# A change to a kernel

A Trainium2 kernel in Tile. Each change is traced through the code before it is run; then its result is given, and at the end why.

## The inputs

From the reference program:

~~~python
D_MODEL = 1024
BATCH = 1
SEQ = 1024
DEPTH = 1
DEC_BATCH = 1
DEC_SEQ = 512
PAST_LEN = 128
HEAD_DIM = 64
A_HEADS = D_MODEL // 128
A_KV_HEADS = 2
A_GROUP = A_HEADS // A_KV_HEADS
B_HEADS = D_MODEL // 128
D_FF = 4 * D_MODEL
GRID_W = 64
Q_BLOCK = 128
NA_WIN_ROWS = 8
NA_WIN_COLS = 16
ROPE_THETA = 10000.0
AXIS_ROPE_DIM = HEAD_DIM // 2
EPS = 1e-6
NEG_INF = -1e30
A_Q_W = A_HEADS * HEAD_DIM
A_KV_W = A_KV_HEADS * HEAD_DIM
B_W = B_HEADS * HEAD_DIM
W_IN_SPLITS = (A_Q_W, A_KV_W, A_KV_W, B_W, B_W, B_W, D_MODEL, D_MODEL)
W_IN_COLS = sum(W_IN_SPLITS)
kernel_name = "gated_gqa_axialrope_natten_encoder"
_drawn_inputs = setup_inputs
def setup_inputs(seed: int = 0) -> dict:
    key = jax.random.key(seed)
    ks = jax.random.split(key, 16)
    f32 = jnp.float32
    nrm = lambda k, shape, s: jax.random.normal(k, shape, f32) * s
    return {
        "x_prompt": nrm(ks[0], (BATCH, SEQ, D_MODEL), 1.0),
        "x_sample": nrm(ks[1], (DEC_BATCH, DEC_SEQ, D_MODEL), 1.0),
        "norm_mix_g": 1.0 + nrm(ks[2], (DEPTH, D_MODEL), 0.02),
        "w_in": nrm(ks[3], (DEPTH, D_MODEL, W_IN_COLS), D_MODEL ** -0.5),
        "a_q_norm_g": 1.0 + nrm(ks[4], (DEPTH, HEAD_DIM), 0.02),
        "a_k_norm_g": 1.0 + nrm(ks[5], (DEPTH, HEAD_DIM), 0.02),
        "b_rel_pos_bias": nrm(ks[6], (DEPTH, B_HEADS, 2 * NA_WIN_ROWS - 1, 2 * NA_WIN_COLS - 1), 0.1),
        "w_proj_a": nrm(ks[7], (DEPTH, A_Q_W, D_MODEL), A_Q_W ** -0.5),
        "w_proj_b": nrm(ks[8], (DEPTH, B_W, D_MODEL), B_W ** -0.5),
        "w_out": nrm(ks[9], (DEPTH, D_MODEL, D_MODEL), D_MODEL ** -0.5),
        "norm_mlp_g": 1.0 + nrm(ks[10], (DEPTH, D_MODEL), 0.02),
        "w_mlp_up": nrm(ks[11], (DEPTH, D_MODEL, D_FF), D_MODEL ** -0.5),
        "w_mlp_down": nrm(ks[12], (DEPTH, D_FF, D_MODEL), D_FF ** -0.5),
        "norm_final_g": 1.0 + nrm(ks[13], (D_MODEL,), 0.02),
    }
def setup_inputs(seed=0):
    import zlib
    import numpy as np
    out = dict(_drawn_inputs(seed))
    spreads = {}
    factors = {'norm_mix_g': 8.0,
     'a_q_norm_g': 8.0,
     'a_k_norm_g': 8.0,
     'b_rel_pos_bias': 6.806,
     'norm_mlp_g': 9.531,
     'norm_final_g': 7.466}
    for name, (base, spread) in spreads.items():
        noise = np.random.default_rng([zlib.crc32(name.encode()), seed]).standard_normal(out[name].shape)
        drawn = base * np.exp(spread * noise) if base else spread * noise
        out[name] = __import__('jax').numpy.asarray(drawn.astype(out[name].dtype))
    for name, factor in factors.items():
        out[name] = (out[name] * factor).astype(out[name].dtype)
    return out
~~~

## The kernel

This version passes the check below. Parts that the changes do not touch are left out, as marked.

~~~python
from contextlib import ExitStack
from functools import partial
import numpy as np
import concourse.bass as bass
import concourse.tile as tile
from concourse import mybir
from concourse.masks import make_identity
from concourse._compat import with_exitstack
F32 = mybir.dt.float32
F32R = mybir.dt.float32r
BF16 = mybir.dt.bfloat16
F16 = mybir.dt.float16
AF = mybir.ActivationFunctionType
ALU = mybir.AluOpType
AX = mybir.AxisListType
P = 128
D = 1024
NC8 = D // P
HD = 64
# ... lines 20 to 24 left out
VTOP = 60000.0
# ... lines 26 to 45 left out
class Fill:
    def __init__(self):
        self.work = []
    def add(self, gen):
# ... lines 50 to 61 left out
def encoder(ctx: ExitStack, tc: tile.TileContext, xs, outs, w):
    nc = tc.nc
    dram = ctx.enter_context(tc.tile_pool(name="dram", bufs=1, space=bass.MemoryType.DRAM))
    cst = ctx.enter_context(tc.tile_pool(name="cst", bufs=1))
    sml = ctx.enter_context(tc.tile_pool(name="sml", bufs=8))
    mix = ctx.enter_context(ExitStack())
    edge = ctx.enter_context(tc.tile_pool(name="edge", bufs=1, side="right"))
    edge_t = edge.tile([P, 24], F32, name="edge_t")
    nc.vector.memset(edge_t, 0.0)
    right = ctx.enter_context(ExitStack())
    s8r = right.enter_context(tc.tile_pool(name="s8r", bufs=NRIGHT, side="right"))
    rawp = mix.enter_context(tc.tile_pool(name="rawp", bufs=3))
    sgp = mix.enter_context(tc.tile_pool(name="sgp", bufs=2))
# ... lines 75 to 80 stand in the diff
        pbig.clear()
        pbig[n] = bigs.enter_context(tc.tile_pool(name=f"pbig{n}", bufs=4 // n, space=bass.MemoryType.PSUM))
    set_bigs(2)
    hd = dram.tile([NTOK, D], F32, name="hd")
    hnd = dram.tile([NTOK, D], F32, name="hnd")
    def phase(name, bufs=2):
        return tc.tile_pool(name=name, bufs=bufs, reuse_waits="tile")
    def slot(shape, dt, name, left=False):
        return (s8l if left else s8r).tile(shape, dt, tag="s8", name=name)
    def slot_left(shape, dt, name):
        return slot(shape, dt, name, True)
    def mm(name):
        return pmm.tile([P, 512], F32, tag="mm", name=name)
# ... lines 94 to 99 left out
    mhalf = cst.tile([P, 8], F32, name="mhalf")
    svs = cst.tile([P, 40], F32, name="svs")
    nc.vector.memset(mhalf, -0.5)
# ... lines 103 to 106 left out
    CW = 16.0 / VTOP**2
    ones = sc[:, 192 : 192 + P]
    def take_weight_scale(pt, q, by, inv):
        nc.vector.tensor_scalar(q, pt, 1e-36, None, op0=ALU.max)
        nc.gpsimd.tensor_tensor(by, q, mhalf[:, 0:1], op=ALU.pow)
        nc.gpsimd.tensor_scalar(inv, q, by, 1.0, op0=ALU.mult, op1=ALU.mult)
    def all_rows(pt, ones, cols, pin=False):
        for i, c in enumerate(cols):
            op = nc.tensor.matmul(pt, ones, c, start=(i == 0), stop=(i == len(cols) - 1))
            if pin:
                tc.keep_in_program_order(op)
    def up_raw(raw, fb, i):
        return nc.sync.dma_start(
            raw,
            w["w_mlp_up"][0][i * 512 : (i + 1) * 512, fb * FB : (fb + 1) * FB].rearrange("(k p) c -> p k c", p=P),
        )
    def first_scales():
        nc.gpsimd.memset(svs[:, 14:15], -1.0)
        for fb in range(3):
            for i in range(2):
                raw = rawp.tile([P, 1024], F32, tag="raw", name=f"rawt{fb}_{i}")
# ... lines 128 to 131 left out
        for fb in range(3):
            yield
            pt = mm(f"fs{fb}")[:, 0:1]
# ... lines 135 to 137 left out
    def row_bcast(dst, src, n, rep=1):
        return nc.sync.dma_start(dst, bass.AP(tensor=src.tensor, offset=src.offset, ap=[[0, P], [0, rep], [1, n]]))
    def setup_tables():
        gq = sgp.tile([P, 512], F32, tag="sg", name="gq", bufs=2)[:, 0:HD].rearrange("p (o d) -> p o d", o=1)
# ... lines 142 to 149 left out
        g8 = sgp.tile([P, 512], F32, tag="sg", name="g8", bufs=2)[0:NC8, 0:P]
        nc.scalar.dma_start(g8, bass.AP(tensor=src.tensor, offset=src.offset, ap=[[P, NC8], [1, P]]))
        ones = sgp.tile([P, 512], F32, tag="sg", name="ones", bufs=2)[0:1, 0:P]
        tc.keep_in_program_order(nc.vector.memset(ones, 1.0))
        return row, g8, ones
    def first_norm(xt, gb, row, g8, ones, pool, nm):
        warm_up(6)
        pt = big("grow")
# ... lines 158 to 165 left out
        tc.keep_in_program_order(nc.scalar.activation(xn, xt, AF.Square, accum_out=ss[:, 0:1]))
# ... lines 167 to 180 left out
    def warm_up(n):
        pt = big("warm")
        for i in range(n):
            nc.tensor.transpose(pt[:, i % 8 * P : (i % 8 + 1) * P], ident, ident)
    def value_scales(pool):
        gc = pool.tile([P, 8], F32, tag="gc", name="gc", bufs=1)
        src = w["norm_mix_g"]
# ... lines 188 to 193 left out
        def load(b):
            off, nh, kb = blocks[b]
            ncol = P if nh == 2 else 256
            raw = rawp.tile([P, 1024], F32, tag="raw", name=f"rawvs{b}")
# ... lines 198 to 205 left out
        for b, (off, nh, kb) in enumerate(blocks):
            rv = raws[b]
            dst = top[:, 0:2, :] if nh == 2 else top[:, 2 + b // 3, kb * 4 : kb * 4 + 4]
            nc.vector.tensor_reduce(
                dst.rearrange("p h k -> p k h") if nh == 2 else dst,
                rv.rearrange("p k (h d) -> p k h d", d=HD) if nh == 2 else rv,
                axis=AX.X,
# ... lines 213 to 222 left out
        nc.vector.tensor_reduce(svs[:, 8:12], top, axis=AX.X, op=ALU.add)
        yield
        pt = mm("vs")[:, 0:4]
        nc.tensor.matmul(pt, ones, svs[:, 8:12], start=True, stop=True)
        nc.vector.tensor_scalar(svs[:, 4:8], pt, 1e-30, None, op0=ALU.add)
        nc.vector.reciprocal(svs[:, 0:4], svs[:, 4:8])
        nc.vector.tensor_scalar(svs[:, 4:8], svs[:, 4:8], 1.0 / PSC, None, op0=ALU.mult)
    pads = []
    def load_pad():
        pad = sgp.tile([P, 512], F32, tag="sg", name="pad", bufs=2)[0:24, :].rearrange("p (h c) -> p h c", h=8)
# ... lines 233 to 241 left out
    def rstd(ss, n, width, name, pin=False):
        m = sml.tile([P, 8], F32, tag="ms", name=f"ms_{name}")
        op = nc.vector.tensor_scalar(m[:, :n], ss, 1.0 / width, EPS, op0=ALU.mult, op1=ALU.add)
        if pin:
            tc.keep_in_program_order(op)
        r = sml.tile([P, 8], F32, tag="rs", name=f"rs_{name}")
        nc.gpsimd.tensor_tensor(r[:, :n], m[:, :n], mhalf[:, :n], op=ALU.pow)
        return r
    def split(hi, lo, src, pin=False):
        op = nc.scalar.activation(hi, src, AF.Copy)
        if pin:
            tc.keep_in_program_order(op)
        n = src.shape[1]
        cut = [0, n // 2, n] if n % 2 == 0 else [0, n]
        for a, b in zip(cut, cut[1:]):
# ... lines 257 to 262 stand in the diff
            if pin:
                tc.keep_in_program_order(op)
    def warm_table(func, after, nm):
# ... lines 266 to 273 stand in the diff
        res = []
        v = src.rearrange("(k p) c -> p k c", p=P)
        hi = lo = None
        for k0 in range(0, nk, kp):
            kn = min(kp, nk - k0)
            raw = rawp.tile([P, 1024], F32, tag="raw", name=f"raw_{name}_{k0}")
            rv = raw.rearrange("p (k c) -> p k c", c=ncol)[:, :kn, :]
            op = nc.sync.dma_start(rv, v[:, k0 : k0 + kn, off : off + ncol])
            if pin:
# ... lines 283 to 297 stand in the diff
                hold.append(cut)
            for i in range(kn):
                res.append((hi[:, kk + i, :], lo[:, kk + i, :]))
        return res
    pending = []
    def flush(pin=False):
        while pending:
            op = pending.pop(0)()
            if pin:
                tc.keep_in_program_order(op)
    def norm_load(x, tt, pool, nm, bufs=2, pin=False):
        xt = pool.tile([P, D], F32, tag="xt", name=f"xt{nm}", bufs=bufs)
        op = nc.sync.dma_start(xt, x[tt * P : (tt + 1) * P, :])
        if pin:
            tc.keep_in_program_order(op)
        return xt
    def norm_tile(src, gb, pool, nm, tag="xn", bufs=2, pin=False, between=None):
        xn = pool.tile([P, D], F32, tag=tag, name=f"xn{nm}", bufs=bufs)
        ss = sml.tile([P, 8], F32, tag="ss", name=f"ss{nm}")
        op = nc.scalar.activation(xn, src, AF.Square, accum_out=ss[:, 0:1])
        if pin:
            tc.keep_in_program_order(op)
        r = rstd(ss[:, 0:1], 1, D, nm, pin)
        if between is not None:
            between()
        op = nc.vector.scalar_tensor_tensor(xn, src, r[:, 0:1], gb, op0=ALU.mult, op1=ALU.mult)
        if pin:
            tc.keep_in_program_order(op)
        return xn
    def norm_to(xn, src, gb, nm):
        ss = sml.tile([P, 8], F32, tag="ss", name=f"ss{nm}")
        nc.scalar.activation(xn, src, AF.Square, accum_out=ss[:, 0:1])
# ... lines 330 to 332 left out
    def transpose_tile(xn, dest, j, nm, pin=False, between=()):
        pt = big(f"pt{nm}")
        for c in range(NC8):
            nc.tensor.transpose(pt[:, c * P : (c + 1) * P], xn[:, c * P : (c + 1) * P], ident)
        view = [
            (
                pt[:, q * 512 : (q + 1) * 512].rearrange("p (c t) -> p c t", t=P),
# ... lines 340 to 344 left out
        for src, hi, lo in view:
# ... lines 346 to 348 left out
        for i, (src, hi, lo) in enumerate(view):
# ... lines 350 to 358 left out
    def open_bb():
        bbs.append(ctx.enter_context(tc.tile_pool(name="bb", bufs=7, side="right", reuse_waits="tile")))
# ... lines 361 to 368 left out
    def pair_t(nm, j, tiles, B, banks, tmp):
# ... lines 370 to 382 left out
        def lo(i, src, eng=nc.vector):
# ... lines 384 to 405 left out
    class Trunk:
# ... lines 407 to 418 left out
        def stat(self, tt, pool, xt, pin=False, xn=None):
# ... lines 420 to 427 left out
        def scale(self, st, gb):
# ... lines 429 to 438 left out
        def p0_first(self, xn, gcol, between):
            hi, lo = self.xhl[0] = new_hl(f"x{self.N}_0", (True, self.NB == 1))
# ... lines 441 to 460 left out
    def run(tr, nxt, first):
        N, x, T, NT, NB = tr.N, tr.x, tr.T, tr.NT, tr.NB
# ... lines 463 to 465 left out
        ND = 4 if NB == 2 else 0
        NP = NT - ND
# ... lines 468 to 472 left out
        def gate(goff, dst, c0=0, c1=NC8):
            nxt_w = load_cols(win, goff + c0 * P, P, f"g{N}_{goff}_{c0}")
            yield
            for c in range(c0, c1):
                wg = nxt_w
                held = []
                if c + 1 < c1:
                    nxt_w = load_cols(win, goff + (c + 1) * P, P, f"g{N}_{goff}_{c + 1}", hold=held)
                for tb in range(NB):
# ... lines 482 to 490 left out
                    sg = sgp.tile([P, 512], F32, tag="sg", name=f"sg{nm}", bufs=2)
# ... lines 492 to 494 left out
        def finish_o(o, n, dst, pool, nm, inv=None):
# ... lines 496 to 501 left out
                b = sgp.tile([P, 512], F32, tag="sg", name=f"ot_{nm}", bufs=2)[0:HD, :]
# ... lines 503 to 510 left out
                raw = rawp.tile([P, 1024], F32, tag="raw", name=f"rawq{N}_{g}_{kb}")
# ... lines 512 to 519 left out
            raw = rawp.tile([P, 1024], F32, tag="raw", name=f"rawkv{N}_{g}")
# ... lines 521 to 529 left out
        def load_v(g, alloc, pin=False, hold=None):
# ... lines 531 to 535 left out
        for g in range(2):
            with phase(f"phR{N}_{g}") as ph:
# ... lines 538 to 564 left out
                        raw = rawp.tile([P, 1024], F32, tag="raw", name=f"rawq{N}_{g}_{kb}")
# ... lines 566 to 575 left out
                    raw = rawp.tile([P, 1024], F32, tag="raw", name=f"rawkv{N}_{g}")
# ... lines 577 to 690 left out
                for tt in range(NT):
# ... lines 692 to 743 left out
                    def rotate(tt, nm, z, zq, r, rt, pin):
# ... lines 745 to 755 left out
                        if ND:
                            if tt >= NP:
                                hi, lo = vpl[:, tt - NP, 0, :], vpl[:, tt - NP, 1, :]
                            else:
                                hi, lo = vhl[:, tt, 0:HD], vhl[:, tt, HD:P]
                            sv = svs[:, g : g + 1]
# ... lines 762 to 820 left out
            with phase(f"phA{N}_{g}") as ph:
                units = [(h, qb) for h in range(4) for qb in range(NB)]
                PP, PT = {}, {}
                inv = svs[:, 4 + g : 5 + g] if ND else None
                def s_tile(u, j):
# ... lines 826 to 836 left out
                    p = ph.tile([P, T], F32, tag="P", name=f"p{nm}", bufs=2 if ND else 8)
# ... lines 838 to 848 left out
                    hl = ph.tile([P, 2, ND * P], F16, tag="H", name=f"hl{nm}", bufs=2)
# ... lines 850 to 861 left out
                def turn(u, kc):
                    h, qb = u
                    pt = mm(f"pT{N}_{g}_{h}_{qb}_{kc}")
                    k0 = kc * P
# ... lines 866 to 869 left out
                    lo = ph.tile([P, 512], F32R, tag="ptl", name=f"ptl{N}_{g}_{h}_{qb}_{kc}", bufs=nb)
# ... lines 871 to 890 left out
                for j in range(4):
                    s_tile(units[0], j)
                    fill.pull(3 if ND else 2)
                queue = []
                for ui, u in enumerate(units):
                    h, qb = u
                    if first:
# ... lines 898 to 900 left out
                        if g == 0 and ui == 2:
                            early["v"] = load_v(1, slot)
                    nxt_u = units[ui + 1] if ui + 1 < len(units) else None
                    sdone, tn, dn = 0, 0, NP
                    for i in range(NT):
                        if ND:
# ... lines 907 to 909 left out
                        if turns and not (ND and i == 0):
                            queue.append((u, i if not ND else tn, turn(u, i if not ND else tn)))
                            tn += 1
                        for _ in range(scores if nxt_u is not None else 0):
                            s_tile(nxt_u, sdone)
                            sdone += 1
                        fill.pull(1 if NB == 1 or i % 4 < 3 else 0)
                        if ND and i == 0:
                            queue.append((u, 0, turn(u, 0)))
                            tn = 1
                        if vals is None:
                            if len(queue) > 2:
                                pv(*queue.pop(0))
                            continue
# ... lines 924 to 927 left out
                            dn += 1
                fill.drain()
                for item in queue:
                    pv(*item)
# ... lines 932 to 949 stand in the diff
                    hold.append(cut)
# ... lines 951 to 965 stand in the diff
                    p_ = mm(f"ppa{N}_{c}_{tb}")
                    cs = slice(tb * 512, tb * 512 + 512)
                    za = pool.tile([P, 512], F32, tag="za", name=f"za{N}_{c}_{tb}", bufs=2)
                    nc.sync.dma_start(za, zg[0][c * P : (c + 1) * P, cs])
                    for k in range(4):
                        mm3(p_, wp[k][0], wp[k][1], oA[k][:, 0, cs], oA[k][:, 1, cs], k == 0, k == 3)
                        if k < 3:
                            yield
                    nc.vector.scalar_tensor_tensor(
# ... lines 975 to 980 stand in the diff
        nq = rows * 16
        set_bigs(1)
        with phase(f"phB{N}") as ph:
            JN = 3 - halves
# ... lines 985 to 987 left out
            def prep(h):
# ... lines 989 to 991 left out
                v = slot([P, 4, rows // 4, P], F32R if JN == 2 else F16, f"vs{N}_{h}")
# ... lines 993 to 1001 left out
            def load_qk(pr, hold=None):
                return (
                    load_cols(win, 768 + pr * P, P, f"bq{N}_{pr}", hold=hold),
                    load_cols(win, 1280 + pr * P, P, f"bk{N}_{pr}", hold=hold),
                )
            def qkproj(pr, wqk, dest):
                wq, wk = wqk
                qT = slot([P, 2, T], F32R, f"qB{N}_{pr}")
                kT = [slot([P, 2, T], F32R, f"kB{N}_{pr}_{e}") for e in range(2)]
                dest[pr] = (qT, kT)
                for tb in range(NB):
                    cs = slice(tb * 512, tb * 512 + 512)
                    pq = mm(f"pqb{N}_{pr}_{tb}")
# ... lines 1015 to 1055 left out
            def s_unit(u):
                h, js = u
                p = ph.tile([P, 2, nkey], F32, tag="pb", name=f"pb{N}_{h}_{js[0]}", bufs=2)
# ... lines 1059 to 1061 left out
                for x, (j, hf) in enumerate((j, hf) for j in js for hf in range(halves)):
# ... lines 1063 to 1086 left out
                    nc.vector.tensor_tensor_reduce(
                        out=sb, in0=so, in1=bm, op0=ALU.add, op1=ALU.min, scale=-1.0, scalar=3e38,
                        accum_out=nm_[:, x : x + 1],
# ... lines 1090 to 1118 left out
            def t_unit(u):
# ... lines 1120 to 1124 left out
                hl = ph.tile([P, 4, 2, 1, P], F32R, tag="bh", name=f"bh{nm}", bufs=2)
                pt = mm(f"ptb{nm}")
# ... lines 1127 to 1135 left out
            def v_unit(u):
                h, js = u
                nm = f"{N}_{h}_{js[0]}"
                hl = PT.pop(u)
                o = mm(f"ob{nm}")
                if halves == 2:
                    ov = o.rearrange("p (i h q) -> p i h q", i=2, h=2)
                    seq = [
                        (ov[:, :, a:b, :], kc, js[0], hl[:, kc, :, a:b, :], n == 0, n == 3)
                        for n, (kc, a, b) in enumerate([(1, 0, 2), (2, 0, 2), (0, 0, 1), (3, 1, 2)])
                    ]
                else:
                    ov = o.rearrange("p (x i q) -> p x i q", x=2, i=2)
                    seq = [
                        (ov[:, x], kc, j, hl[:, 2 * x + kc, :, 0, :], kc == 0, kc == 1)
# ... lines 1151 to 1153 left out
                for dst, kc, j, part, first_, last_ in seq:
                    nc.tensor.matmul(
                        dst, strips[h][:, j, kc, :], part, start=first_, stop=last_, skip_group_check=True
                    )
                ps = slice(64 * (h % 2), 64 * (h % 2) + 64) if h >= 6 else slice(0, 64)
                t = ph.tile([HD, 512], F32, tag="ot", name=f"ot_B{nm}", bufs=1)
                b = ph.tile([P, 512], F32, tag="os", name=f"os_B{nm}", bufs=2)[ps]
                if JN == 1:
                    nc.scalar.activation(t, o[HD:P], AF.Copy, scale=svs[HD:P, 6 + h // 4 : 7 + h // 4])
                    nc.vector.scalar_tensor_tensor(
                        b, o[0:HD], svs[0:HD, 6 + h // 4 : 7 + h // 4], t, op0=ALU.mult, op1=ALU.add
                    )
                else:
                    nc.scalar.activation(t, o[HD:P], AF.Copy)
                    nc.vector.tensor_tensor(b, o[0:HD], t, op=ALU.add)
                if halves == 2:
                    b0, b1 = b[:, 0:256], b[:, 256:512]
                    def place(t_):
                        return t_[:, js[0] * 256 : js[0] * 256 + 256]
                else:
                    bv = b.rearrange("p (x i q) -> p x i q", x=2, i=2)
                    b0, b1 = bv[:, :, 0, :], bv[:, :, 1, :]
                    def place(t_):
                        v = t_.rearrange("p (j q) -> p j q", q=P)
                        return v[:, 1:3] if js[0] == 1 else v[:, 0:4:3]
                nc.gpsimd.tensor_tensor(b0, b0, b1, op=ALU.add)
                if h < 6:
# ... lines 1181 to 1193 stand in the diff
            prep(0)
            fill.add(gate(3328, zg[1]))
            wqk = load_qk(0)
            fill.pull(1)
            for _ in qkproj(0, wqk, qk):
# ... lines 1199 to 1202 left out
            per = 2 * len(groups)
# ... lines 1204 to 1206 left out
            for i in range(n + LS + LV):
                if NB == 1:
# ... lines 1209 to 1213 left out
                if i < n:
# ... lines 1215 to 1218 left out
                    if i % per == (6 if JN == 1 else 2) and i + 2 < n:
                        while held:
                            held.pop(0)()
                        qp = qkproj(i // per + 1, wqk, qk)
                        for _ in range(NC8):
                            next(qp)
                    if i % per == per - 1 and qp is not None:
# ... lines 1226 to 1233 left out
                if i % per == 0 and i // per < 3:
                    wqk = load_qk(i // per + 1, held)
                if i == n - (6 if first else 9):
                    pa = proj_a(ph, held)
                    next(pa)
                if i == n - (4 if JN == 2 else 8):
                    fill.drain()
                    fill.add(pa)
                if qp is not None and NB == 2:
# ... lines 1243 to 1251 left out
        set_bigs(2)
        mgs = {}
        with phase(f"phG{N}") as ph:
            oX = load_o(1) + oX3
            wos = [None, None]
# ... lines 1257 to 1263 stand in the diff
                    r = rawp.tile([P, 1024], F32, tag="raw", name=f"hn0_{t}")
                    nc.sync.dma_start(r, hnd[t * P : (t + 1) * P, :])
                    res.append(r)
                    if between:
                        between.pop(0)()
                return res
            xr_of = {}
            def rows_late(tt):
                xr = ph.tile([P, D], F32, tag="k4", name=f"xr{N}_1_{tt}", bufs=4)[:, 0:512]
                op = nc.sync.dma_start(xr, x[tt * P : (tt + 1) * P, 512:1024])
                if tt == NT - 1:
                    tc.keep_in_program_order(op)
                xr_of[tt] = xr
            def pool_wp(shape, dt, name):
                return ph.tile(shape, dt, tag="k4", name=name, bufs=4)
            def pool_wo(shape, dt, name):
                parts.append(name)
                if len(parts) <= 6:
                    return slot(shape, dt, name, nxt is None and len(parts) > 4)
                return ph.tile(shape, dt, tag="wo", name=name, bufs=2)
            fsc = first_scales() if not first else iter(())
# ... lines 1285 to 1296 stand in the diff
                    nc.sync.dma_start(zs_of[tb], zg[1][c * P : (c + 1) * P, tb * 512 : tb * 512 + 512])
                    pp_of[tb] = mm(f"ppb{nm}")
                todo = [(tb, k) for tb in range(NB) for k in range(4)]
                if c == 0:
                    todo.sort(key=lambda e: e[1] == 3)
                for tb, k in todo:
                    mv = [oX[k][:, i, tb * 512 : tb * 512 + 512] for i in range(2)]
                    mm3(pp_of[tb], wp[k][0], wp[k][1], mv[0], mv[1], k == 0, k == 3)
                    if k < 3:
# ... lines 1306 to 1317 stand in the diff
            gb = gb[:, 0]
            if first:
                nc.vector.tensor_reduce(svs[:, 16:17], gb, axis=AX.X, op=ALU.max, apply_absolute_value=True)
                nc.vector.tensor_scalar(
                    svs[:, 17:18], svs[:, 16:17], 1e-30, 4.0 * D**0.5 / VTOP, op0=ALU.add, op1=ALU.mult
                )
                nc.vector.reciprocal(svs[:, 16:17], svs[:, 17:18])
            nc.scalar.activation(gb, gb, AF.Copy, scale=svs[:, 16:17])
            gn = None
            if nxt is not None:
# ... lines 1328 to 1331 left out
            for half in range(2):
                wo = wos[half]
                hc = slice(half * 512, half * 512 + 512)
                for tt in range(NT):
# ... lines 1336 to 1339 left out
                    later = half == 1 and nxt is None and tb == 1
                    if later:
                        if tt not in xr_of:
                            rows_late(tt)
                        xr = xr_of.pop(tt)
                    else:
                        xr = tmp_zs(f"xr{nm}")
                        nc.sync.dma_start(xr, x[tt * P : (tt + 1) * P, hc])
                    ht = hs_[tt // 2][:, tt % 2, :] if tb == 0 else None
                    if ht is None and half == 1 and not later:
                        ht = ph.tile([P, D], F32, tag="k4", name=f"ht{nm}", bufs=4)
                        nc.sync.dma_start(ht[:, 0:512], hd[rows_, 0:512])
                    if half == 1 and nxt is not None and tt == 0:
                        for t_ in (0, 1, 2, 3):
                            if t_ < 2:
                                xa[t_] = ph.tile([P, D], F32, tag="k4", name=f"xa{N}_{t_}", bufs=4)
                            else:
                                xa[t_] = rawp.tile([P, D], F32, tag="raw", name=f"xa{N}_{t_}")
                            nc.sync.dma_start(xa[t_], nxt.x[t_ * P : (t_ + 1) * P, :])
                        ahead.append((0, norm_tile(xa[0], gn, ph, f"n{N}_0", "k4", 4)))
                    if half == 0 and NB == 1:
                        if tt == 0:
                            both = [big(f"op{N}_{i}") for i in range(2)]
                            o4 = [b_[:, q * 512 : q * 512 + 512] for b_ in both for q in range(2)]
                        todo = [(k, i) for k in range(NC8) for i in range(4)] if tt == 0 else []
                        o = o4[tt]
                    else:
                        o = mm(f"op{nm}")
# ... lines 1368 to 1378 left out
                            k == NC8 - 1,
                        )
                    if half == 1 and nxt is not None and tt + 1 < NT:
                        ahead.append((tt + 1, norm_tile(xa[tt + 1], gn, ph, f"n{N}_{tt + 1}", "k4", 4, True)))
# ... lines 1383 to 1389 stand in the diff
                            (nc.scalar if half == 1 else nc.gpsimd).dma_start(hd[rows_, hc], ht[:, hc])
                        elif half == 1:
# ... lines 1392 to 1401 stand in the diff
                        if later:
                            late_norms.append(r0)
                        else:
                            hn = norm_tile(ht, gb, ph, f"h{nm}", "k4", 4)
                            nc.gpsimd.dma_start(hnd[rows_, :], hn)
                        if nxt is None:
                            if tt == 2:
                                hn_t = hn_raw(0)
                            if tt == 3:
                                right.close()
                                open_bb()
                                a11 = sgp.tile([P, 4, P], F32, tag="sg", name="a11", bufs=2)
# ... lines 1414 to 1416 left out
                            if 3 <= tt <= 5:
                                j = tt - 3
                                if j == 2:
                                    a0 = B0["rest", 0]
                                    nc.scalar.activation(a0[:, 0], a11, AF.Copy, scale=col(0))
                                    nc.vector.scalar_tensor_tensor(
                                        a0[:, 1], a11, col(0), a0[:, 0], op0=ALU.mult, op1=ALU.subtract
                                    )
                                    first_a0.append(a0)
                                both = [big(f"pt0_{j}_{i}") for i in range(2)]
                                banks = [b_[:, q * 512 : q * 512 + 512] for b_ in both for q in range(2)]
                                pair_t(f"0_{j}", j, hn_t, B0, banks, tmp_zs)
                                if j < 2:
                                    early = [lambda: [rows_late(t) for t in (5, 6)], lambda: rows_late(7)]
# ... lines 1431 to 1436 stand in the diff
        bb = bbs[0]
        kh = ms.enter_context(phase("kh", 16))
        k4 = ms.enter_context(phase("k4", 8))
        k2 = ms.enter_context(phase("k2", 14))
        ps = ms.enter_context(tc.tile_pool(name="ps", bufs=8, space=bass.MemoryType.PSUM, reuse_waits="tile"))
# ... lines 1442 to 1458 left out
        def bank(name):
            return ps.tile([P, 512], F32, tag="ps", name=name)
        def t2(name, shape=(P, 512), dt=F32):
            return k2.tile(list(shape), dt, tag="k2", name=name)
        def raw4(name):
            return rw.tile([P, D], F32, tag="rw", name=name)
        def cut(hi, lo, src):
            nc.scalar.activation(hi, src, AF.Copy)
            nc.vector.tensor_tensor(lo, src, hi.bitcast(F32), op=ALU.subtract)
        def cut16(hi, lo, src, by):
            nc.scalar.activation(hi, src, AF.Copy, scale=by)
            nc.vector.scalar_tensor_tensor(lo, src, by, hi, op0=ALU.mult, op1=ALU.subtract)
        def row_sums(raw, n, nm):
            junk = t2(f"sq{nm}", (P, 1024), BF16)
            nc.scalar.activation(junk, raw, AF.Square, accum_out=col(n))
        def chunk_scale(fb):
            raw = raw_up[0, fb]
            n = 48 + 2 * (fb % 8)
            def take():
                pt = bank(f"sc{fb}")[:, 0:1]
# ... lines 1479 to 1489 left out
        def down_load(n):
            g, i, r_ = n // 4 % NG, n % 4, n // 16
            raw = as_rows(spare[n % 5])
            W_S.dma_start(raw, wd_v[r_, g, :, i, :])
            to_sum.append(lambda: row_sums(raw, 128 + n, f"wd{n}"))
        def down_scale(src, by):
            def top():
                nc.vector.tensor_reduce(col(173), src, axis=AX.X, op=ALU.max)
            def take():
                pt = bank(f"sw{by}")[:, 0:1]
# ... lines 1500 to 1511 left out
        INV = {"d": 170, "r": 171}
# ... lines 1513 to 1544 left out
        gl, hl = [], {}
# ... lines 1546 to 1570 left out
        def up_steps(st, ops):
            nm = f"{st[0]}_{st[1]}"
            raw = raw_up.pop(st)
# ... lines 1574 to 1602 left out
        def up(st, A, B, side):
# ... lines 1604 to 1611 left out
            def prod(out, i, bi, more):
                for k in range(4):
                    mm3(
# ... lines 1615 to 1621 left out
                        pin=True,
# ... lines 1623 to 1863 left out
        def h_load(b, half):
            for q in (2 * b, 2 * b + 1):
                hc = slice(half * 512, half * 512 + 512)
# ... lines 1867 to 1871 left out
        def final(t):
# ... lines 1873 to 1875 left out
            dst = outs[0][t * P : (t + 1) * P, :] if t < 4 else outs[1][(t - 4) * P : (t - 3) * P, :]
# ... lines 1877 to 1900 left out
        def final_last(o, e, t, before):
# ... lines 1902 to 1913 left out
            by = col(INV["r"])
# ... lines 1915 to 1926 left out
        def final_scale(t, h, y, width):
            s_ = early[t]
            dst = outs[1][(t - 4) * P : (t - 3) * P, :]
# ... lines 1930 to 1942 left out
        def gain(o, b, half, j):
            t = b * NTB + j
            h = hs[t // 3][:, t % 3, half * 512 : half * 512 + 512]
            by = col(INV["r"])
# ... lines 1947 to 1956 left out
        for i, (p, g, j) in enumerate(order):
# ... lines 1958 to 1970 left out
            fresh = acc[j] is None
            if fresh:
                acc[j] = bank(f"dn{p}_{j}")
            if i + 1 == len(order):
                hi, lo = a_hl.pop((p, g, j))
                e = bank(f"dne{p}_{j}")[:, 0:256]
                for out, c0 in ((acc[j][:, 0:256], 0), (e, 256)):
                    for k in range(4):
                        t = b_hl[p, g][k]
                        mm3(
                            out, hi[:, k, :], lo[:, k, :], t[:, 0, c0 : c0 + 256], t[:, 1, c0 : c0 + 256],
# ... lines 1982 to 2004 left out
                if p == 7:
                    todo.append(lambda t=NTB + j: final_half(t))
                if p == 2:
                    scales = final_rest(NTB + j, 512 if j + 2 < NTB else 256)
# ... lines 2009 to 2014 stand in the diff
    t = np.arange(n)
    inv = np.float32(10000.0) ** (-np.arange(0, 32, 2, dtype=np.float32) / np.float32(32))
    ang = np.concatenate(
        [(t // GRID_W).astype(np.float32)[:, None] * inv, (t % GRID_W).astype(np.float32)[:, None] * inv], axis=-1
# ... lines 2019 to 2039 left out
_WEIGHTS = [
    "norm_mix_g", "w_in", "a_q_norm_g", "a_k_norm_g", "b_rel_pos_bias", "w_proj_a", "w_proj_b",
    "w_out", "norm_mlp_g", "w_mlp_up", "w_mlp_down", "norm_final_g",
]
_OUTS = [(1, 1024, 1024), (1, 512, 1024)]
def kernel(**inputs):
# ... lines 2046 to 2049 left out
    def given(name, a):
        a = np.ascontiguousarray(a)
        arrays[f"in_{name}_dram"] = a
        return nc.dram_tensor(f"in_{name}_dram", a.shape, mybir.dt.from_np(a.dtype), kind="ExternalInput").ap()
# ... lines 2054 to 2059 left out
    outs = [nc.dram_tensor(f"out_{i}_dram", s, F32, kind="ExternalOutput").ap() for i, s in enumerate(_OUTS)]
# ... lines 2061 to 2064 left out
~~~

## The check

Each version is built for the chip and then run in the instruction-level simulator with its race detector on. The run must end, and the outputs must be finite and agree with the reference within bounds. A version can fail by a data race, a semaphore race, a deadlock, NaN or inf, wrong values, a read of memory that it has not written, or a refusal by the build. The simulator fills memory that was never written with NaN and refuses most reads of bytes that still belong to an earlier tile. Tile gives a tile its slot at its first write; tiles of one tag take their slots in the order in which the code first writes them, while other ready work may be reordered; a deadlock over slots is found when the kernel is built.

## Change 1, to the kernel above

~~~diff
--- before.py
+++ after.py
@@ -75,6 +75,7 @@
     s8l = mix.enter_context(tc.tile_pool(name="s8l", bufs=NLEFT))
     pmm = mix.enter_context(tc.tile_pool(name="pmm", bufs=4, space=bass.MemoryType.PSUM))
     bigs = mix.enter_context(ExitStack())
+    jk = mix.enter_context(ExitStack())
     pbig = {}
     def set_bigs(n):
         bigs.close()
@@ -257,6 +258,47 @@
             op = nc.vector.tensor_tensor(lo[:, a:b], src[:, a:b], hi[:, a:b].bitcast(F32), op=ALU.subtract)
             if pin:
                 tc.keep_in_program_order(op)
+    def split16(hi, lo, src, by):
+        nc.scalar.activation(hi, src, AF.Copy, scale=by)
+        n = src.shape[1]
+        cut = [0, n // 2, n] if n % 2 == 0 else [0, n]
+        if len(src.shape) == 4:
+            parts = [[x[:, :, j] for x in (lo, src, hi)] for j in range(src.shape[2])]
+        else:
+            parts = [[x[:, a:b] for x in (lo, src, hi)] for a, b in zip(cut, cut[1:])]
+        for lo_, src_, hi_ in parts:
+            nc.vector.scalar_tensor_tensor(lo_, src_, by, hi_, op0=ALU.mult, op1=ALU.subtract)
+    def sv(n):
+        return svs[:, n : n + 1]
+    junk = []
+    def square_of(raw, n):
+        nc.scalar.activation(junk[0][:, 0 : raw.shape[1]], raw, AF.Square, accum_out=edge_t[:, n : n + 1])
+    SQ = {"w_proj_a": 0, "w_proj_b": 8, "w_out": 16}
+    WBY = {"w_proj_a": 20, "w_proj_b": 21, "w_out": 22}
+    def project_scales():
+        on = sgp.tile([P, 512], F32, tag="sg", name="won", bufs=2)[:, 0:P]
+        nc.gpsimd.memset(on, CW)
+        e3 = edge_t.rearrange("p (w n) -> p w n", n=8)
+        nc.vector.tensor_reduce(svs[:, 26:29], e3, axis=AX.X, op=ALU.add)
+        pt = mm("wsc")[:, 0:3]
+        nc.tensor.matmul(pt, on, svs[:, 26:29], start=True, stop=True)
+        nc.vector.tensor_scalar(svs[:, 26:29], pt, 1e-16, None, op0=ALU.max)
+        nc.gpsimd.tensor_tensor(svs[:, 20:23], svs[:, 26:29], mhalf[:, 0:3], op=ALU.pow)
+        nc.gpsimd.tensor_tensor(svs[:, 26:29], svs[:, 26:29], svs[:, 20:23], op=ALU.mult)
+        def scaled(dst, a, by):
+            nc.gpsimd.tensor_scalar(dst, a, by, 1.0, op0=ALU.mult, op1=ALU.mult)
+        for br in range(2):
+            nc.vector.tensor_tensor(sv(23 + br), sv(2 * br), sv(2 * br + 1), op=ALU.min)
+            nc.vector.reciprocal(sv(30 + br), sv(23 + br))
+            scaled(sv(30 + br), sv(30 + br), sv(26 + br))
+        nc.vector.reciprocal(sv(32), sv(31))
+        nc.vector.tensor_tensor(sv(33), sv(30), sv(31), op=ALU.add)
+        nc.vector.tensor_scalar(sv(34), sv(33), VTOP * 512**0.5 / 4.0, None, op0=ALU.mult)
+        nc.vector.reciprocal(sv(35), sv(34))
+        scaled(sv(36), sv(30), sv(32))
+        scaled(sv(37), sv(31), sv(35))
+        nc.gpsimd.tensor_scalar(sv(37), sv(37), 0.5, 1.0, op0=ALU.mult, op1=ALU.mult)
+        scaled(sv(38), sv(34), sv(28))
     def mm3(out, ah, al, bh, bl, start, stop, pin=False, **kw):
         for n, (a, b) in enumerate(((ah, bh), (ah, bl), (al, bh))):
             op = nc.tensor.matmul(out, a, b, start=start and n == 0, stop=stop and n == 2, **kw)
@@ -266,8 +308,10 @@
         d = sml.tile([P, 4], F32, tag="wt", name=f"wt{nm}", bufs=2)[:, 0:1]
         nc.scalar.activation(d, after, func)
     win = w["w_in"][0]
-    def load_cols(src, off, ncol, name, alloc=None, pin=False, hold=None):
+    def load_cols(src, off, ncol, name, alloc=None, pin=False, hold=None, of=None):
         alloc = alloc or slot
+        pair = of is not None and of[0]
+        WT = F16 if pair else F32R
         kp = 1024 // ncol
         per = 2048 // ncol
         nk = src.shape[0] // P
@@ -283,15 +327,22 @@
                 tc.keep_in_program_order(op)
             if nk * ncol * 2 <= 2048:
                 if hi is None:
-                    both = alloc([P, 2, nk, ncol], F32R, f"w_{name}")
+                    both = alloc([P, 2, nk, ncol], WT, f"w_{name}")
                     hi, lo = both[:, 0], both[:, 1]
                 kk = k0
             else:
                 if k0 % per == 0:
-                    hi = alloc([P, min(per, nk), ncol], F32R, f"wh_{name}_{k0}")
-                    lo = alloc([P, min(per, nk), ncol], F32R, f"wl_{name}_{k0}")
+                    hi = alloc([P, min(per, nk), ncol], WT, f"wh_{name}_{k0}")
+                    lo = alloc([P, min(per, nk), ncol], WT, f"wl_{name}_{k0}")
                 kk = k0 % per
-            cut = partial(split, hi[:, kk : kk + kn, :], lo[:, kk : kk + kn, :], rv, pin)
+            args = (hi[:, kk : kk + kn, :], lo[:, kk : kk + kn, :], rv)
+            if pair:
+                cut = partial(split16, *args, sv(WBY[of[1]]))
+            else:
+                cut = partial(split, *args, pin)
+                if of is not None:
+                    n = SQ[of[1]] + of[2] + k0 // kp
+                    square_of(rv.rearrange("p k c -> p (k c)"), n)
             if hold is None:
                 cut()
             else:
@@ -932,18 +983,20 @@
         aside.close()
         mA = {}
         wp_b = []
+        OT = F16 if ND else F32R
         oX3 = []
         def load_o(br, hold=None):
             parts = []
             for k in range(4 - br):
                 raw = rawp.tile([P, 1024], F32, tag="raw", name=f"rawo{N}_{br}_{k}")
                 nc.sync.dma_start(raw[:, :T], (oad, obd)[br][k * P : (k + 1) * P, :])
-                t = slot([P, 2, T], F32R, f"oX{N}_{br}_{k}", first and br + k == 0)
+                t = slot([P, 2, T], OT, f"oX{N}_{br}_{k}", first and br + k == 0)
                 if br == 0:
-                    cut = partial(split, t[:, 0, :], t[:, 1, :], raw[:, :T])
+                    args = (t[:, 0, :], t[:, 1, :], raw[:, :T])
                 else:
                     hl = [t[:, i, :].rearrange("p (r j c) -> p r j c", j=4, c=16) for i in range(2)]
-                    cut = partial(split, hl[0], hl[1], raw[:, :T].rearrange("p (j r c) -> p r j c", j=4, c=16))
+                    args = (hl[0], hl[1], raw[:, :T].rearrange("p (j r c) -> p r j c", j=4, c=16))
+                cut = partial(split16, *args, sv(23 + br)) if ND else partial(split, *args)
                 if hold is None or k < 3:
                     cut()
                 else:
@@ -951,15 +1004,15 @@
                 parts.append(t)
             return parts
         def proj_a(pool, hold):
-            nxt_w = load_cols(w["w_proj_a"][0], 0, P, f"pa{N}_0", slot_left)
+            nxt_w = load_cols(w["w_proj_a"][0], 0, P, f"pa{N}_0", slot_left, of=(ND, "w_proj_a", 0))
             oA = load_o(0, hold)
             yield
             for c in range(NC8):
                 wp = nxt_w
                 if c + 1 < NC8:
-                    nxt_w = load_cols(w["w_proj_a"][0], (c + 1) * P, P, f"pa{N}_{c + 1}", slot_left)
+                    nxt_w = load_cols(w["w_proj_a"][0], (c + 1) * P, P, f"pa{N}_{c + 1}", slot_left, of=(ND, "w_proj_a", c + 1))
                 else:
-                    wp_b.append(load_cols(w["w_proj_b"][0], 0, P, f"pb{N}_0"))
+                    wp_b.append(load_cols(w["w_proj_b"][0], 0, P, f"pb{N}_0", of=(ND, "w_proj_b", 0)))
                 for tb in range(NB):
                     if c % 4 == 0:
                         mA[tb, c // 4] = slot([P, 4, 512], F32, f"mA{N}_{tb}_{c}", True)
@@ -975,6 +1028,8 @@
                         mA[tb, c // 4][:, c % 4, :], za, 1.0, p_, op0=ALU.add, op1=ALU.mult
                     )
                     yield
+        if first:
+            junk.append(jk.enter_context(tc.tile_pool(name="junk", bufs=1)).tile([P, 1024], BF16, name="junk"))
         kr_n = 12 if halves == 2 else 8
         nkc = kr_n // 4
         nkey = kr_n * 32
@@ -1181,13 +1236,18 @@
                     late.append(lambda: nc.scalar.dma_start(place(obd[h * HD : h * HD + HD, :]), b0))
                     return
                 if not oX3:
-                    oX3.append(slot([P, 2, T], F32R, f"oX{N}_1_3"))
+                    oX3.append(slot([P, 2, T], OT, f"oX{N}_1_3"))
                 def token(t_):
                     v = t_.rearrange("p (r j c) -> p j r c", j=4, c=16)
                     return v[:, js[0]] if halves == 2 else v[:, 1:3] if js[0] == 1 else v[:, 0:4:3]
                 hi, lo = (token(oX3[0][ps, i, :]) for i in range(2))
                 b0 = b0.rearrange("p (r c) -> p r c" if halves == 2 else "p x (r c) -> p x r c", c=16)
                 def cut():
+                    if ND:
+                        by = svs[ps, 24:25]
+                        nc.scalar.activation(hi, b0, AF.Copy, scale=by)
+                        nc.vector.scalar_tensor_tensor(lo, b0, by, hi, op0=ALU.mult, op1=ALU.subtract)
+                        return
                     nc.scalar.activation(hi, b0, AF.Copy)
                     nc.vector.tensor_tensor(lo, b0, hi.bitcast(F32), op=ALU.subtract)
                 late.append(cut)
@@ -1257,7 +1317,7 @@
             parts = []
             bc = {}
             def tmp_zs(name):
-                return ph.tile([P, 512], F32, tag="zs", name=name, bufs=6 if nxt is not None else 8)
+                return ph.tile([P, 512], F32, tag="zs", name=name, bufs=5 if nxt is not None else 8)
             def hn_raw(j, between=None):
                 res = []
                 for t in (j, j + 3):
@@ -1285,12 +1345,12 @@
             for c in range(NC8):
                 wp = wp_b.pop(0)
                 for c_ in {0: (1, 2), NC8 - 2: (), NC8 - 1: ()}.get(c, (c + 2,)):
-                    wp_b.append(load_cols(w["w_proj_b"][0], c_ * P, P, f"pb{N}_{c_}", pool_wp))
+                    wp_b.append(load_cols(w["w_proj_b"][0], c_ * P, P, f"pb{N}_{c_}", pool_wp, of=(ND, "w_proj_b", c_)))
                 zs_of, pp_of = {}, {}
                 for tb in range(NB):
                     if c % 4 == 0:
                         mgs[tb, c // 4] = [
-                            slot([P, 4, 512], F32R, f"mg{N}_{tb}_{c}_{i}", NB == 1 or tb == 1) for i in range(2)
+                            slot([P, 4, 512], OT, f"mg{N}_{tb}_{c}_{i}", NB == 1 or tb == 1) for i in range(2)
                         ]
                     nm = f"{N}_{c}_{tb}"
                     zs_of[tb] = tmp_zs(f"zs{nm}")
@@ -1306,12 +1366,18 @@
                         continue
                     sg, p_ = zs_of[tb], pp_of[tb]
                     nc.vector.scalar_tensor_tensor(sg, sg, 1.0, p_, op0=ALU.add, op1=ALU.mult)
-                    nc.vector.tensor_tensor(sg, sg, mA[tb, c // 4][:, c % 4, :], op=ALU.add)
+                    ma = mA[tb, c // 4][:, c % 4, :]
                     hi, lo = (mgs[tb, c // 4][i][:, c % 4, :] for i in range(2))
+                    if ND:
+                        nc.vector.scalar_tensor_tensor(sg, ma, sv(36), sg, op0=ALU.mult, op1=ALU.add)
+                        nc.scalar.activation(hi, sg, AF.Copy, scale=sv(37))
+                        nc.vector.scalar_tensor_tensor(lo, sg, sv(37), hi, op0=ALU.mult, op1=ALU.subtract)
+                        continue
+                    nc.vector.tensor_tensor(sg, sg, ma, op=ALU.add)
                     nc.scalar.activation(hi, sg, AF.Copy, scale=0.5)
                     nc.vector.scalar_tensor_tensor(lo, sg, 0.5, hi.bitcast(F32), op0=ALU.mult, op1=ALU.subtract)
                 if c == 5:
-                    wos[0] = load_cols(w["w_out"][0], 0, 512, f"o{N}_0", pool_wo)
+                    wos[0] = load_cols(w["w_out"][0], 0, 512, f"o{N}_0", pool_wo, of=(ND, "w_out", 0))
             hs_ = {i: slot([P, 2, D], F32, f"h{N}_{i}") for i in range(2)}
             gb = ph.tile([P, 1, D], F32, tag="gb", name=f"gbm{N}", bufs=1)
             row_bcast(gb, w["norm_mlp_g"], D)
@@ -1383,7 +1449,10 @@
                     for _ in range((0, 2, 1, 1)[tt] if half == 1 and nxt is not None else 0):
                         nxt.p0_t(*ahead.pop(0))
                     if ht is not None:
-                        op = nc.vector.tensor_tensor(ht[:, hc], o, xr, op=ALU.add)
+                        if ND:
+                            op = nc.vector.scalar_tensor_tensor(ht[:, hc], o, sv(38), xr, op0=ALU.mult, op1=ALU.add)
+                        else:
+                            op = nc.vector.tensor_tensor(ht[:, hc], o, xr, op=ALU.add)
                         if half == 1 and nxt is not None:
                             tc.keep_in_program_order(op)
                         if nxt is None:
@@ -1392,10 +1461,10 @@
                             st = slice(0, D) if tb == 0 else hc
                             nc.gpsimd.dma_start(hd[rows_, st], ht[:, st])
                     else:
-                        nc.vector.tensor_tensor(xr, o, xr, op=ALU.add)
+                        nc.vector.scalar_tensor_tensor(xr, o, sv(38), xr, op0=ALU.mult, op1=ALU.add)
                         (nc.gpsimd if later else nc.scalar).dma_start(hd[rows_, hc], xr)
                     if half == 0 and tt == 0:
-                        wos[1] = load_cols(w["w_out"][0], 512, 512, f"o{N}_1", pool_wo)
+                        wos[1] = load_cols(w["w_out"][0], 512, 512, f"o{N}_1", pool_wo, of=(ND, "w_out", 4))
                     elif half == 0 or tt < 3:
                         next(fsc, None)
                     if half == 1:
@@ -1431,6 +1500,8 @@
                                     hn_t = hn_raw(j + 1, early if j else None)
             while ahead:
                 nxt.p0_t(*ahead.pop(0))
+            if first:
+                project_scales()
     def mlp():
         ms = ctx.enter_context(ExitStack())
         rw = ms.enter_context(phase("rw", 6))
@@ -2009,6 +2080,8 @@
     trunks = [Trunk(0, xs[0], 0), Trunk(1, xs[1], 512)]
     for i, tr in enumerate(trunks):
         run(tr, trunks[i + 1] if i + 1 < len(trunks) else None, i == 0)
+        if i == 0:
+            jk.close()
     mix.close()
     mlp()
 def _rope_table(n):
~~~

### Trace

1. The diff in order.
   - Stack `jk` is added after `bigs`.
   - New helpers are `split16`, `sv`, `junk`, `square_of`, `SQ`/`WBY` and `project_scales`. They touch `edge_t` columns 0 to 23, `svs` columns 20 to 38 and, as inputs, 0 to 3, one `sg` tile and one `mm` bank.
   - `load_cols` gains `of`, with F16 tiles when `of[0]` is true.
   - `load_o`, `oX3` and `mgs` use `OT`.
   - `proj_a` and the `w_proj_b` and `w_out` loads pass `of`.
   - Trunk 0 opens pool `junk` (one [P,1024] BF16 tile).
   - The late `cut` gets an F16 branch.
   - `zs` goes from 6 to 5 buffers when `nxt` exists.
   - The merge and the residual add get scales.
   - `project_scales()` runs at the end of trunk 0, and `jk.close()` follows.

2. Which trunk does what? `Trunk(0, xs[0], 0), Trunk(1, xs[1], 512)` puts 512 rows in trunk 0, so NB=1, ND=0, NT=4. Trunk 1 has NB=2, ND=4, NT=8. So trunk 0 splits in F32R and measures squares, and trunk 1 uses F16. Every `of` carries ND, and `load_o`, `oX3` and `mgs` follow `OT`. In trunk 1 all four operands of `mm3(p_, ...)`, `mm3(pp_of...)` and the w_out product are therefore F16. No F32R/F16 mix is left.

3. Are all 24 `edge_t` columns written once, by the right load?
   - w_proj_a has nk=4, ncol=128, kp=8, so k0=0 only. n = 0 + c gives 0..7, with c=0 before the loop and c+1 up to 7 inside it.
   - w_proj_b gives 8 for c=0, 9 and 10 at trip c=0, then c+2 up to 15 at trip c=5. Trips 6 and 7 add none.
   - w_out has ncol=512, kp=2, nk=8, so k0//kp = 0..3. It gives 16..19 with offset 0 and 20..23 with offset 4.
   
   `accum_out` has the form used for `ss`, which takes no prior memset. Each weight is seen whole: 8 x 128 columns, or 2 x 512.

4. `square_of` writes `junk[0][:, 0 : raw.shape[1]]`, 512 wide for the projections and 1024 for w_out. Both fit. `junk` is appended in `run` before phB, while the first `of` load comes from `next(pa)` inside phB. The repeated overwrites are on ScalarE, and Tile orders them as accesses to one tile.

5. Pool order: `junk` opens after phA ends and `aside.close()`, and before `with phase(f"phB{N}")`. phB and phG close before `jk.close()`. `set_bigs` opens and closes PSUM pools only. The printed lines open nothing on the left above `junk` that outlives `run`.

6. Space: phG of trunk 0 gains 2048 bytes (junk) and loses one `zs` buffer, 512 x 4 = 2048 bytes. The net is zero. phB gains 2 KiB, and its total cannot be formed because its remaining tiles are left out. In trunk 1 the F16 tiles only shrink: `s8` tiles of [P,2,1024] take 4 KiB, and tag `wo` goes from 8 to 4 KiB.

7. Does `zs` with 5 buffers stall? In trunk 0 each trip c allocates one `zs` tile, consumed in that trip by the merge. Each tt allocates one `xr`, consumed by the residual add into `ht`. At tt=0 of half 0 the matmuls use the two `big` tiles and not `zs`. No printed line holds more than a few `zs` tiles at once, so slots free in program order.

8. `project_scales` inputs: columns 0..3 of `svs` come from `value_scales`, which writes `svs[:, 0:4]` by reciprocal. Does it run before the end of trunk 0? It is a generator, and its caller is left out. Trunk 1 needs `svs[:, g : g + 1]` already in its first phR, where `svs` scales the values, which fits a run during trunk 0. The exact line is not printed. Columns 20 to 38 lie inside [P,40]. Among printed lines columns 0..12, 14, 16 and 17 are used, so nothing printed overlaps.

9. Weight scale: the matmul with `on`=CW gives S = 16·F²/VTOP², F being the Frobenius norm. `pow` with -0.5 gives VTOP/(4F), and S times it gives 4F/VTOP, its inverse. |w|·scale is at most 15000, finite in F16. For w_proj_a F is about 32, scale about 469, and entries are about 20, so hi and lo together keep about 22 bits. Columns 26, 27 and 28 then hold the inverses.

10. Merge scale: call A = s23/inv_a and B = s24/inv_b.
    - sv(30)=1/A, sv(31)=1/B, sv(32)=B, sv(36)=B/A.
    - `mA` is A times its true value, so `ma*sv(36)+sg` is B times the true sum.
    - sv(37)=0.5/(B·sv(34)), which restores the 0.5 of the old branch.
    - sv(34) = (1/A+1/B)·VTOP·√512/4. The norm of a 512-long o is at most √512·VTOP/s, and a column norm is at most inv·VTOP/4, so the result stays within VTOP.
    - sv(38)=sv(34)·inv_o undoes both factors.
    
    The bound is loose, so hi may be well below 1. F16 steps of about 6e-8 in lo still leave a small relative error.

11. Are the o scales right? `min(sv(0), sv(1))` covers both A groups, and attention output is a convex mix of values whose inverse scale has been applied (`inv`, `svs[..., 6 + h // 4]`). B uses column 24 in `load_o(1)` (23+1) and `svs[ps, 24:25]` in the late `cut`. The same scale feeds all four k, and the `ps` partitions agree for b0, hi, lo and the scalar.

12. Shapes: in `load_o(1)` the views are [P,16,4,16]. `split16` slices `[:, :, j]` for j=0..3 into [P,16,16], covering all 1024 elements. For w_out `rv` is [P,2,512], cut [0,1,2]. The outputs are SBUF F16 and the scalars are [P,1] fp32 pointers, which the Trainium skill's VectorE page allows. No GpSimd operand is PSUM: `pt` is read by `nc.vector.tensor_scalar` only.

13. The unguarded `scalar_tensor_tensor(xr, o, sv(38), xr, ...)` sits where `ht is None`. With tb=0 `ht` is `hs_`, so trunk 0 never takes it. Trunk 1 has sv(38).

14. Name clash: `sv = svs[:, g : g + 1]` stands in `run`, and a local `sv` there would shadow the helper, making `sv(23 + br)` a call on an access pattern. The line is at the body indentation of `def rotate(tt, nm, z, zq, r, rt, pin)`, with `tt` a parameter of it. Read as part of that function, the name stays local to it. The eleven lines between are left out, so this reading is supported but not proven.

15. `won` takes an `sg` slot and `wsc` an `mm` bank at the end of trunk 0, after the gate and output products have been consumed. Both are read once and freed.

16. Forecast: no certain fault appears in the printed lines. The riskiest new access is the read of `sv(0)` to `sv(3)` in `project_scales`, closed by the reciprocal into `svs[:, 0:4]` if that runs in trunk 0. The `sv` name and the 2 KiB in phB remain as lesser risks. A pass is the likelier result.

Verdict before the run: it passes the check (chance of passing: 73 in 100).

### Result

The version passed the check. It also gave the right result on a Trainium2 chip.

## Why change 1 passed

A near version read memory that it had not written, or went out of bounds:

~~~text
RuntimeError: Attempt to read data for sbuf tensor oXs1_0_0_11002 (id: 1890) accessed memory that's potentially conflicting with
  - xs1_0h1_4343 (line 90, id: 738)
~~~

From that version to this one:

~~~diff
--- before.py
+++ after.py
@@ -264,7 +264,7 @@
         cut = [0, n // 2, n] if n % 2 == 0 else [0, n]
         if len(src.shape) == 4:
-            parts = [(x[:, :, j] for x in (lo, src, hi)) for j in range(src.shape[2])]
+            parts = [[x[:, :, j] for x in (lo, src, hi)] for j in range(src.shape[2])]
         else:
-            parts = [(x[:, a:b] for x in (lo, src, hi)) for a, b in zip(cut, cut[1:])]
+            parts = [[x[:, a:b] for x in (lo, src, hi)] for a, b in zip(cut, cut[1:])]
         for lo_, src_, hi_ in parts:
             nc.vector.scalar_tensor_tensor(lo_, src_, by, hi_, op0=ALU.mult, op1=ALU.subtract)
~~~

The easiest place to break is `split16`, which must write every part of `lo`. Its `parts` is built in full before the loop `for lo_, src_, hi_ in parts:`. The inner square brackets cut the three operands while `a`, `b` or `j` still have that part's values. For `load_o(0)` in the longer trunk, n = 1024 and the cuts are 0:512 and 512:1024, so two `scalar_tensor_tensor` calls fill all of `lo`.

The near version used round brackets. A Python generator evaluates its first iterable at once, but reads `a` and `b` only when consumed. By then the outer comprehension has finished, so both parts become 512:1024. In the four-dimensional branch every part would take j = 3. `hi` is written whole by the activation, while `lo` columns 0:512 are never written.

The message fits: a read of `oXs1_0_0_11002`, the tile of `load_o` with br = 0 and k = 0, met bytes conflicting with `xs1_0h1_4343`, an earlier tile. The reader is likely the `mm3` in `proj_a`, since the message names no instruction. The deciding rule is Python's late binding, seen in the code; the check's rule on bytes of an earlier tile makes it visible. The four-dimensional case of the near version was not run to its own failure.

The trace in hindsight. The forecast was right. The nearest deciding step is 12, which walks the slices and says they cover the data; it does not test when the slice bounds are bound, the point on which the near version failed.

Step 8 is false in "columns 0..12": the printed slices `svs[:, 0:4]`, `svs[:, 4:8]` and `svs[:, 8:12]` end at column 11. Step 14 misplaces the line `sv = svs[:, g : g + 1]`: it stands one level deeper than the body of `rotate`, under `if ND:`, which is itself at that body indentation; its reading of the scope is unchanged.

Step 8 rested on the left-out caller of `value_scales`, step 14 on the left-out lines around the local `sv`, and step 6 on a phB total that could not be formed. The pass settles all three: the scales are present, the helper is callable where used, and the build finds space.

To carry over. When a helper splits a write into parts through nested comprehensions, check whether each inner expression is a list or a generator, and write out the bounds each part really has when the loop consumes it, so that the parts together cover the tile.
